# Input normalisation at kernel start: x staged in the dense region, row scale applied by a diagonal matmul, and startup loads reordered

A Trainium2 kernel in raw Bass, reviewed for correctness before it was run.

## The reference

~~~python
import math
import jax, jax.numpy as jnp
from jax import lax
import numpy as np
D_MODEL = 1024
BATCH = 1
SEQ = 512
DEPTH = 1
CHUNK = 64
QBLK = 128
N_HEADS_A = 4
HEAD_DIM_A = 64
V_DIM_A = 2 * HEAD_DIM_A
ATTN_WIDTH = N_HEADS_A * V_DIM_A
CONV_WIDTH = D_MODEL // 2
CONV_K = 31
N_REL_BUCKETS = 32
REL_MAX_DIST = 128
N_GROUPS = 8
EXPERTS_PER_GROUP = 8
N_EXPERTS = N_GROUPS * EXPERTS_PER_GROUP
TOP_K = 2
D_EXPERT = D_MODEL // 2
MOE_BLK = 128
EPS = 1e-6
Q_COLS = N_HEADS_A * 2 * HEAD_DIM_A
K_COLS = N_HEADS_A * 2 * HEAD_DIM_A
V_COLS = ATTN_WIDTH
GLU_COLS = 2 * CONV_WIDTH
GATE_COLS = 2 * D_MODEL
IN_COLS = Q_COLS + K_COLS + V_COLS + GLU_COLS + GATE_COLS
kernel_name = "hybrid_diffattn_conformer_hmoe_block"
def rmsnorm(x, g):
    xf = x.astype(jnp.float32)
    y = xf * lax.rsqrt(jnp.mean(xf * xf, axis=-1, keepdims=True) + EPS)
    return (y * g.astype(jnp.float32)).astype(x.dtype)
def layernorm(x, g, b):
    xf = x.astype(jnp.float32)
    mu = jnp.mean(xf, axis=-1, keepdims=True)
    xc = xf - mu
    y = xc * lax.rsqrt(jnp.mean(xc * xc, axis=-1, keepdims=True) + EPS)
    return (y * g.astype(jnp.float32) + b.astype(jnp.float32)).astype(x.dtype)
def rel_bucket(rel):
    nb = N_REL_BUCKETS // 2
    max_exact = nb // 2
    ret = jnp.where(rel > 0, nb, 0)
    n = jnp.abs(rel)
    nf = jnp.maximum(n, 1).astype(jnp.float32)
    large = max_exact + (jnp.log(nf / max_exact) / math.log(REL_MAX_DIST / max_exact)
                         * (nb - max_exact)).astype(jnp.int32)
    large = jnp.minimum(large, nb - 1)
    return ret + jnp.where(n < max_exact, n, large)
def diff_attention(q, k, v, lam, rel_bias):
    B, S = q.shape[0], q.shape[1]
    nq = S // QBLK
    scale = HEAD_DIM_A ** -0.5
    qb = q.reshape(B, nq, QBLK, N_HEADS_A, 2, HEAD_DIM_A).transpose(1, 0, 2, 3, 4, 5)
    kpos = jnp.arange(S)
    neg = jnp.finfo(jnp.float32).min
    def block(args):
        qblk, i = args
        qpos = i * QBLK + jnp.arange(QBLK)
        s = jnp.einsum('bqhmd,bkhmd->bhmqk', qblk, k).astype(jnp.float32) * scale
        bias = rel_bias.astype(jnp.float32)[rel_bucket(kpos[None, :] - qpos[:, None])]
        s = s + bias.transpose(2, 0, 1)[None, :, None]
        mask = (kpos[None, :] // CHUNK) <= (qpos[:, None] // CHUNK)
        s = jnp.where(mask[None, None, None], s, neg)
        p = jax.nn.softmax(s, axis=-1)
        a = p[:, :, 0] - lam * p[:, :, 1]
        return jnp.einsum('bhqk,bkhv->bqhv', a.astype(v.dtype), v)
    out = lax.map(block, (qb, jnp.arange(nq)))
    return out.transpose(1, 0, 2, 3, 4).reshape(B, S, N_HEADS_A, V_DIM_A)
def causal_depthwise_conv(u, w, b):
    C = u.shape[-1]
    y = lax.conv_general_dilated(u, w[:, None, :].astype(u.dtype), window_strides=(1,),
                                 padding=[(CONV_K - 1, 0)],
                                 dimension_numbers=('NWC', 'WIO', 'NWC'),
                                 feature_group_count=C)
    return y + b.astype(u.dtype)
def hier_moe(h, w_rg, b_rg, w_re, b_re, w_g, w_u, w_d):
    B, S, D = h.shape
    N = B * S
    hf = h.reshape(N, D)
    lg = (hf @ w_rg + b_rg).astype(jnp.float32)
    pg = jax.nn.softmax(lg, axis=-1)
    grp = jnp.argmax(lg, axis=-1)
    pg_top = jnp.take_along_axis(pg, grp[:, None], axis=-1)
    le = (hf @ w_re + b_re).astype(jnp.float32).reshape(N, N_GROUPS, EXPERTS_PER_GROUP)
    le_sel = jnp.take_along_axis(le, grp[:, None, None], axis=1)[:, 0]
    top_v, top_j = lax.top_k(le_sel, TOP_K)
    wts = pg_top * jax.nn.softmax(top_v, axis=-1)
    eid = grp[:, None] * EXPERTS_PER_GROUP + top_j
    A = N * TOP_K
    eid_f = eid.reshape(A)
    tok_f = jnp.repeat(jnp.arange(N), TOP_K)
    w_f = wts.reshape(A)
    order = jnp.argsort(eid_f)
    se, stok, sw = eid_f[order], tok_f[order], w_f[order]
    counts = jax.ops.segment_sum(jnp.ones((A,), jnp.int32), eid_f, num_segments=N_EXPERTS)
    starts = jnp.cumsum(counts) - counts
    pcounts = ((counts + MOE_BLK - 1) // MOE_BLK) * MOE_BLK
    pends = jnp.cumsum(pcounts)
    pstarts = pends - pcounts
    dest = pstarts[se] + (jnp.arange(A) - starts[se])
    P = A + N_EXPERTS * MOE_BLK
    nb = P // MOE_BLK
    row_tok = jnp.full((P,), N, jnp.int32).at[dest].set(stok)
    row_w = jnp.zeros((P,), jnp.float32).at[dest].set(sw)
    blk_e = jnp.minimum(jnp.searchsorted(pends, jnp.arange(nb) * MOE_BLK, side='right'),
                        N_EXPERTS - 1)
    xin = jnp.take(hf, row_tok, axis=0, mode='fill', fill_value=0).reshape(nb, MOE_BLK, D)
    def expert_block(args):
        xb, e = args
        return (jax.nn.silu(xb @ w_g[e]) * (xb @ w_u[e])) @ w_d[e]
    yb = lax.map(expert_block, (xin, blk_e)).reshape(P, D)
    yb = yb * row_w[:, None].astype(yb.dtype)
    out = jnp.zeros((N, D), hf.dtype).at[row_tok].add(yb, mode='drop')
    return out.reshape(B, S, D)
def setup_inputs(seed: int = 0) -> dict:
    key = jax.random.key(seed)
    ks = jax.random.split(key, 26)
    def nrm(k, shape, scale):
        return jax.random.normal(k, shape, jnp.float32) * scale
    L, D = DEPTH, D_MODEL
    return {
        "x": nrm(ks[0], (BATCH, SEQ, D), 1.0),
        "w_in": nrm(ks[1], (L, D, IN_COLS), D ** -0.5),
        "lambda_q1": nrm(ks[2], (L, HEAD_DIM_A), 0.1),
        "lambda_k1": nrm(ks[3], (L, HEAD_DIM_A), 0.1),
        "lambda_q2": nrm(ks[4], (L, HEAD_DIM_A), 0.1),
        "lambda_k2": nrm(ks[5], (L, HEAD_DIM_A), 0.1),
        "g_subln": 1.0 + nrm(ks[6], (L, V_DIM_A), 0.02),
        "rel_bias": nrm(ks[7], (N_REL_BUCKETS, N_HEADS_A), 0.2),
        "w_attn_up": nrm(ks[8], (L, ATTN_WIDTH, D), ATTN_WIDTH ** -0.5),
        "w_dw": nrm(ks[9], (L, CONV_K, CONV_WIDTH), CONV_K ** -0.5),
        "b_dw": nrm(ks[10], (L, CONV_WIDTH), 0.02),
        "g_conv_ln": 1.0 + nrm(ks[11], (L, CONV_WIDTH), 0.02),
        "b_conv_ln": nrm(ks[12], (L, CONV_WIDTH), 0.02),
        "w_conv_pw2": nrm(ks[13], (L, CONV_WIDTH, D), CONV_WIDTH ** -0.5),
        "b_conv_pw2": nrm(ks[14], (L, D), 0.02),
        "w_out": nrm(ks[15], (L, D, D), D ** -0.5),
        "g_mix": 1.0 + nrm(ks[16], (L, D), 0.02),
        "g_ffn": 1.0 + nrm(ks[17], (L, D), 0.02),
        "w_router_group": nrm(ks[18], (L, D, N_GROUPS), D ** -0.5),
        "b_router_group": nrm(ks[19], (L, N_GROUPS), 0.01),
        "w_router_expert": nrm(ks[20], (L, D, N_EXPERTS), D ** -0.5),
        "b_router_expert": nrm(ks[21], (L, N_EXPERTS), 0.01),
        "w_exp_gate": nrm(ks[22], (L, N_EXPERTS, D, D_EXPERT), D ** -0.5),
        "w_exp_up": nrm(ks[23], (L, N_EXPERTS, D, D_EXPERT), D ** -0.5),
        "w_exp_down": nrm(ks[24], (L, N_EXPERTS, D_EXPERT, D), D_EXPERT ** -0.5),
        "g_final": 1.0 + nrm(ks[25], (D,), 0.02),
    }
def reference(x, w_in, lambda_q1, lambda_k1, lambda_q2, lambda_k2, g_subln, rel_bias,
              w_attn_up, w_dw, b_dw, g_conv_ln, b_conv_ln, w_conv_pw2, b_conv_pw2, w_out,
              g_mix, g_ffn, w_router_group, b_router_group, w_router_expert, b_router_expert,
              w_exp_gate, w_exp_up, w_exp_down, g_final):
    B, S, D = x.shape
    o_q = 0
    o_k = o_q + Q_COLS
    o_v = o_k + K_COLS
    o_glu = o_v + V_COLS
    o_gate = o_glu + GLU_COLS
    for l in range(DEPTH):
        lam_init = 0.8 - 0.6 * math.exp(-0.3 * l)
        h = rmsnorm(x, g_mix[l])
        proj = h @ w_in[l]
        q = proj[..., o_q:o_k].reshape(B, S, N_HEADS_A, 2, HEAD_DIM_A)
        k = proj[..., o_k:o_v].reshape(B, S, N_HEADS_A, 2, HEAD_DIM_A)
        v = proj[..., o_v:o_glu].reshape(B, S, N_HEADS_A, V_DIM_A)
        glu = proj[..., o_glu:o_gate]
        gates = jax.nn.sigmoid(proj[..., o_gate:])
        lam = (jnp.exp(jnp.sum(lambda_q1[l].astype(jnp.float32) * lambda_k1[l].astype(jnp.float32)))
               - jnp.exp(jnp.sum(lambda_q2[l].astype(jnp.float32) * lambda_k2[l].astype(jnp.float32)))
               + lam_init)
        o = diff_attention(q, k, v, lam, rel_bias)
        o = rmsnorm(o, g_subln[l]) * (1.0 - lam_init)
        y_attn = o.reshape(B, S, ATTN_WIDTH) @ w_attn_up[l]
        u = glu[..., :CONV_WIDTH] * jax.nn.sigmoid(glu[..., CONV_WIDTH:])
        u = causal_depthwise_conv(u, w_dw[l], b_dw[l])
        u = jax.nn.silu(layernorm(u, g_conv_ln[l], b_conv_ln[l]))
        y_conv = u @ w_conv_pw2[l] + b_conv_pw2[l]
        merged = gates[..., :D] * y_attn + gates[..., D:] * y_conv
        x = x + merged @ w_out[l]
        x = x + hier_moe(rmsnorm(x, g_ffn[l]), w_router_group[l], b_router_group[l],
                         w_router_expert[l], b_router_expert[l],
                         w_exp_gate[l], w_exp_up[l], w_exp_down[l])
    return rmsnorm(x, g_final)
_drawn_inputs = setup_inputs
def setup_inputs(seed=0):
    import zlib
    import numpy as np
    out = dict(_drawn_inputs(seed))
    spreads = {}
    factors = {'g_subln': 10.534,
     'g_conv_ln': 13.082,
     'b_conv_ln': 13.62,
     'b_conv_pw2': 10.194,
     'b_router_group': 25.118,
     'b_router_expert': 30.363,
     'g_final': 7.924,
     'lambda_k2': 2.728,
     'g_ffn': 5.582}
    for name, (base, spread) in spreads.items():
        noise = np.random.default_rng([zlib.crc32(name.encode()), seed]).standard_normal(out[name].shape)
        drawn = base * np.exp(spread * noise) if base else spread * noise
        out[name] = __import__('jax').numpy.asarray(drawn.astype(out[name].dtype))
    for name, factor in factors.items():
        out[name] = (out[name] * factor).astype(out[name].dtype)
    return out
~~~

## The kernel before

This version passed the check below.

Parts that the change does not touch are left out, as marked.

~~~python
import math
from contextlib import ExitStack
import numpy as np
import concourse.bass as bass
from concourse import mybir
F32 = mybir.dt.float32
I32 = mybir.dt.int32
U32 = mybir.dt.uint32
F32R = mybir.dt.float32r
ALU = mybir.AluOpType
ACT = mybir.ActivationFunctionType
X = mybir.AxisListType.X
P = 128
SEQ, D = 512, 1024
T = SEQ // P
KD = D // P
CHUNK = 64
HEADS, HD, VD = 4, 64, 128
CW = 512
KC = CW // P
TAPS = 31
EARLY = (18, 10, 5)
BUCKETS, MAX_DIST = 32, 128
GROUPS, EPG = 8, 8
NE = GROUPS * EPG
DE = 512
BLK = 64
AHEAD = 2
MAXB = 80
MINLOOP = 2 * SEQ // BLK - AHEAD
NW = 512
EPS = 1e-6
LAM_INIT = 0.8 - 0.6 * math.exp(0.0)
NEG = -3.0e38
FAR = 1.0e6
NBANK = 3
VEC_ROWS = [("g_mix", KD), ("b_pw2", KD), ("b_dw", KC), ("g_ln", KC), ("b_ln", KC), ("g_sub", 1)]
VEC, NVEC = {}, 0
# ... lines 39 to 41 left out
CONST = {}
# ... lines 43 to 47 left out
NCONST = _at
def constants():
# ... lines 50 to 59 left out
    put("pos", np.tile(np.arange(BLK), (P, 1)))
    put("block", np.tile(np.arange(MAXB + 1), (P, 1)))
    put("lane8", np.tile(np.arange(EPG), (P, 1)))
# ... lines 63 to 66 left out
    put("ahead_slot", np.tile(BLK * np.arange(AHEAD), (P, 1)))
# ... lines 68 to 77 left out
GLU = [("glu_b", 0), ("glu_a", 0), ("glu_b", 1), ("glu_b", 2), ("glu_a", 1), ("glu_b", 3), ("glu_a", 2), ("glu_a", 3)]
# ... lines 79 to 99 left out
PLAN = plan()
AT = {key: n for n, key in enumerate(PLAN)}
CHUNKS = ["glu_b", "glu_a", "q", "k", "v", "g0", "g1", "g2", "g3", "pw2", "up", "o0", "o1"]
LAST_TILE = {"glu_b": ("glu_b", 3), "glu_a": ("glu_a", 3), "q": ("q", 3), "k": ("k", 3), "v": ("v", 3),
             "g0": ("gate", 3), "g1": ("gate", 7), "g2": ("gate", 11), "g3": ("gate", 15),
             "pw2": ("yc", KD - 1), "up": ("ya", KD - 1), "o0": ("out", 6), "o1": ("out", 7)}
PLACE = {"glu_b": 0, "glu_a": 1, "q": 0, "k": 1, "v": 0, "g0": 1, "g1": 0, "g2": 1, "g3": 0,
         "pw2": 1, "up": 2, "o0": 0, "o1": 1}
NRING = 3
PIECES = GLU + [(name, j) for name in CHUNKS[2:9] for j in range(4)]
PIECE_TILE = [("v", T - 1) if name == "v" else
              ("gate", 4 * int(name[1]) + j) if name[0] == "g" and name[1:].isdigit() else (name, j)
              for name, j in PIECES]
BY_SCALAR = 24
# ... lines 114 to 130 left out
CONV = conv_groups()
CONV_AT = {op: n for n, op in enumerate(op for group in CONV for op in group)}
def block_kernel(nc, a, out):
    def ap(name):
        return a[name]
    y_dram = nc.dram_tensor("expert_rows", [4 * SEQ, D // 2], F32, kind="Internal").ap()
    bias_dram = nc.dram_tensor("bias_rows", [HEADS, 5 * P], F32, kind="Internal").ap()
    with ExitStack() as ctx:
        def sb(name, shape, dt=F32):
            return ctx.enter_context(nc.sbuf_tensor("sb_" + name, shape, dt))
        def overlaid(name, shape):
            with nc.sbuf_tensor("sb_" + name + "_r", shape, F32R) as rounded:
                pass
            return sb(name, shape), rounded
        def ps(name, shape):
            return ctx.enter_context(nc.psum_tensor("ps_" + name, shape, F32))
        def sem(name):
            return ctx.enter_context(nc.semaphore(name))
        consts = sb("consts", [P, NCONST])
        x, x_r = overlaid("x", [P, T, D])
        h2_sb, hT = overlaid("hT", [P, KD, SEQ])
        weights, weights_r = overlaid("weights", [P, 2 * 6, 4, DE])
        v_sb = sb("v_sb", [P, T, CW])
        scratch = sb("scratch", [P, 4096])
        pad = sb("pad", [P, KC, SEQ + TAPS - 1])
        conv = sb("conv", [P, KC, SEQ])
# ... lines 157 to 167 left out
        def const(name, rows=P):
            at, w = CONST[name]
            return consts[0:rows, at:at + w]
        ident = const("ident")
        ring = weights[:, 6:12, :, :].rearrange("p (r a) b c -> p r (a b) c", r=NRING)
        ring_r = weights_r[:, 6:12, :, :].rearrange("p (r a) b c -> p r (a b) c", r=NRING)
        dense = weights[:, 0:6, :, :].rearrange("p a b c -> p (a b c)")
        dense_r = weights_r[:, 0:6, :, :].rearrange("p a b c -> p (a b c)")
        gates = dense[:, 0:16 * SEQ].rearrange("p (m s) -> p m s", s=SEQ)
        w_high = {name: ring_r[:, 2, :, :] for name in CHUNKS[:9]}
        w_high["v"] = dense_r[:, 8 * SEQ:16 * SEQ].rearrange("p (c n) -> p c n", n=NW)
        def high_of(n):
            at = (n % 4) * P
            return w_high[PIECES[n][0]][:, :, at:at + P]
        qT = dense[:, 16 * SEQ:20 * SEQ].rearrange("p (m s) -> p m s", s=SEQ)
        kT = dense[:, 20 * SEQ:24 * SEQ].rearrange("p (m s) -> p m s", s=SEQ)
        w_low = {name: ring_r[:, PLACE[name], :, :] for name in CHUNKS[:9]}
        hT_low = x_r[:, :, :].rearrange("p t d -> p (t d)").rearrange("p (c s) -> p c s", s=SEQ)
        xn = dense[:, 0:T * D].rearrange("p (t d) -> p t d", t=T)
        sig_b = scratch[:, 0:2048].rearrange("p (m s) -> p m s", s=SEQ)
        s_sb = scratch[:, 0:2048].rearrange("p (b m s) -> p b m s", b=2, m=2)
        a_sb = scratch[:, 2048:3072].rearrange("p (b s) -> p b s", b=2)
        aT = scratch[:, 3072:4096].rearrange("p (b s) -> p b s", b=2)
        o_raw = pad[:, :, :].rearrange("p c s -> p (c s)")[:, 0:HEADS * T * VD].rearrange("p (s v) -> p s v", v=VD)
        oT = h2_sb[:, 0:HEADS, :]
        h2 = h2_sb[:, :, :].rearrange("p c s -> p (c s)").rearrange("p (t d) -> p t d", t=T)
        onehot2 = scratch[:, 0:512].rearrange("p (t k s) -> p t k s", t=T, k=2)
        onehot = scratch[:, 512:768].rearrange("p (t s) -> p t s", t=T)
        rows_sb = scratch[:, 768:1280]
        hTb = scratch[:, 1280:1792].rearrange("p (c s) -> p c s", s=P)
        gsig = scratch[:, 2048:2304]
        act = scratch[:, 2304:2560]
        actT = scratch[:, 2560:2816].rearrange("p (c s) -> p c s", s=P)
        y_sb = scratch[:, 2816:3840].rearrange("p (b s) -> p b s", b=2)
        g_fin = g_ffn
        def h2T(t):
            return scratch[:, t * D:(t + 1) * D].rearrange("p (c s) -> p c s", s=P)
        spare = [[v_sb[:, :, :].rearrange("p t n -> p (t n)"), 0], [conv[:, :, :].rearrange("p t n -> p (t n)"), 0],
                 [strip[:, :, :].rearrange("p t n -> p (t n)"), 0]]
        def temp(*shape, rows=P):
# ... lines 208 to 210 left out
            place[1] += n
            if len(shape) == 2:
                view = view.rearrange("p (a b) -> p a b", b=shape[1])
            if len(shape) == 3:
                view = view.rearrange("p (a b c) -> p a b c", b=shape[1], c=shape[2])
            if len(shape) == 4:
                view = view.rearrange("p (a b c d) -> p a b c d", b=shape[1], c=shape[2], d=shape[3])
            return view
# ... lines 219 to 232 left out
        ps_o = ps("o", [P, 512])
        ps_oT = ps("oT", [P, P])
        conv_sum = [ps_s[:, 0, :], ps_s[:, 1, :], ps_t[:, :], ps_o[:, :]]
        ps_gu, ps_rows, ps_hTb = bank
        ps_actT = ps_t
        ps_y, ps_slots = ps_s[:, 0, :], ps_s[:, 1, :]
        in_const, in_small, in_bcast = sem("in_const"), sem("in_small"), sem("in_bcast")
        in_x = [sem(f"in_x{t}") for t in range(T)]
        in_ring = [sem(f"in_ring{i}") for i in range(NRING)]
        in_router = sem("in_router")
        bias_out, in_strip = sem("bias_out"), sem("in_strip")
        tile_done = sem("tile_done")
        bank_out = [sem(f"bank_out{i}") for i in range(NBANK)]
        link_v = sem("link_v")
        link_s = sem("link_s")
        x_sq, x_rms, xn_ready = sem("x_sq"), sem("x_rms"), sem("xn_ready")
        tick_set = sem("tick_set")
        eps_set, conv_step, var_step = sem("eps_set"), sem("conv_step"), sem("var_step")
        vec_ready, hT_high = sem("vec_ready"), sem("hT_high")
        high_s, high_g, w_split = sem("high_s"), sem("high_g"), sem("w_split")
        rb_done, rb_ready = sem("rb_done"), sem("rb_ready")
        lam_sum, lam_exp = sem("lam_sum"), sem("lam_exp")
        pad_zero = sem("pad_zero")
        scores_done = sem("scores_done")
        max_ready, exp_ready = sem("max_ready"), sem("exp_ready")
        a_ready, aT_done, aT_ready = sem("a_ready"), sem("aT_done"), sem("aT_ready")
        o_done, o_copied, o_sq = sem("o_done"), sem("o_copied"), sem("o_sq")
        o_mean, o_rms, on_ready = sem("o_mean"), sem("o_rms"), sem("on_ready")
        xc_ready, sq_ready = sem("xc_ready"), sem("sq_ready")
        ln_ready, u_ready = sem("ln_ready"), sem("u_ready")
        gate_ready, merged = sem("gate_ready"), sem("merged")
# ... lines 264 to 284 left out
        def cols(n):
            col[0] += n
            assert col[0] <= 512
            return small[:, col[0] - n:col[0]]
        ssq, rms, rstd = cols(T), cols(T), cols(T)
        lam_dot, lam_e, neg_lam, gsub = cols(2), cols(2), cols(1), cols(1)
        nmax, esum, eratio = cols(4), cols(2 * HEADS * T), cols(2)
# ... lines 292 to 303 left out
        ln = sb("ln", [P, SEQ])
        eps_col = small[:, 511:512]
        w_in = ap("w_in")[0].rearrange("(c p) n -> p c n", p=P)
        OQ, OK, OV, OG = 0, 512, 1024, 1536
        chunk_src = {
# ... lines 309 to 311 left out
        for j in range(4):
            at = OG + 2 * CW + j * NW
            chunk_src[f"g{j}"] = w_in[:, :, at:at + NW]
        w_out = ap("w_out")[0].rearrange("(c p) n -> p c n", p=P)
        chunk_src["o0"], chunk_src["o1"] = w_out[:, :, 0:NW], w_out[:, :, NW:D]
        def of_parity(b):
            return slice(b % 2, b % 2 + 1) if isinstance(b, int) else bass.ds(b & 1, 1)
        def place(b, i, n=1):
            if isinstance(b, int):
# ... lines 321 to 327 left out
        def chunk_ready(eng, name):
            before = [c for c in CHUNKS[:CHUNKS.index(name)] if PLACE[c] == PLACE[name]]
            eng.wait_ge(in_ring[PLACE[name]], 16 * (len(before) + 1))
        def tile_ready(eng, kind, m):
            eng.wait_ge(tile_done, AT[kind, m] + 1)
        def copied(kind, m):
            return bank_out[AT[kind, m] % NBANK]
        def tile_out(eng, kind, m):
            eng.wait_ge(copied(kind, m), AT[kind, m] // NBANK + 1)
        def bank_of(kind, m):
            return bank[AT[kind, m] % NBANK]
        STEPS = HEADS * T
        block = ctx.enter_context(nc.Block())
        @block.sync
        def _(sp):
            for t in range(T):
                sp.dma_start(x[:, t, :], ap("x")[0, t * P:(t + 1) * P, :]).then_inc(in_x[t], 16)
            sp.wait_ge(in_const, 16)
            sp.wait_ge(in_small, 16 * (len(VEC_ROWS) + 2))
            for n, name in enumerate(CHUNKS):
                before = [c for c in CHUNKS[:n] if PLACE[c] == PLACE[name]]
                if name == "up":
                    tile_ready(sp, *PIECE_TILE[-1])
                elif before:
                    tile_ready(sp, *LAST_TILE[before[-1]])
                if name in ("up", "pw2"):
                    src = ap("w_attn_up" if name == "up" else "w_conv_pw2")[0].rearrange("(c p) n -> p c n", p=P)
                    sp.dma_start(chunk(name), src).then_inc(in_ring[PLACE[name]], 16)
                else:
                    sp.dma_start(chunk(name), chunk_src[name]).then_inc(in_ring[PLACE[name]], 16)
                if name == "q":
                    sp.dma_start(g_ffn[:, :], ap("g_ffn")[0].partition_broadcast(P)).then_inc(in_router, 16)
                    sp.dma_start(b_r[:, 0:GROUPS], ap("b_router_group")[0].partition_broadcast(P)).then_inc(in_router, 16)
                    sp.dma_start(b_r[:, GROUPS:], ap("b_router_expert")[0].partition_broadcast(P)).then_inc(in_router, 16)
                    sp.dma_start(w_r[:, :, 0:GROUPS],
                                 ap("w_router_group")[0].rearrange("(p c) n -> p c n", c=KD)).then_inc(in_router, 16)
                    sp.dma_start(w_r[:, :, GROUPS:],
                                 ap("w_router_expert")[0].rearrange("(p c) n -> p c n", c=KD)).then_inc(in_router, 16)
            wg = ap("w_exp_gate")[0].rearrange("e (p h c) f -> e h p c f", h=2, c=4)
            wu = ap("w_exp_up")[0].rearrange("e (p h c) f -> e h p c f", h=2, c=4)
            wd = ap("w_exp_down")[0].rearrange("e (h j p) n -> e h p j n", h=2, p=P)
            def load_sixth(b, i, e):
                dst = weights[:, place(b, i), :, :]
                if i < 4:
                    dst = dst.rearrange("p a c n -> p (a c) n")
                    src = (wg, wu)[i % 2][e, i // 2].rearrange("e p c f -> (e p) c f")
                else:
                    dst = dst.rearrange("p a (j q) n -> p (a j) (q n)", j=2)
                    src = wd[e, i - 4].rearrange("e p j n -> (e p) j n")
                sp.dma_start(dst, src).then_inc(in_w[i], 16)
            for t in range(T):
                sp.dma_start(x[:, t, :], ap("x")[0, t * P:(t + 1) * P, :]).then_inc(in_x[t], 16)
            zero, one = slice(0, 1), slice(1, 2)
            sp.wait_ge(scores_done, STEPS)
# ... lines 382 to 396 left out
            sp.wait_ge(listed, 1)
            sp.dma_start(g_fin[:, :], ap("g_final").partition_broadcast(P)).then_inc(in_gfin, 16)
            nblk = sp.value_load(count_i[0:1, 0:1], min_val=MINLOOP, max_val=MAXB - AHEAD)
            with sp.Fori(0, nblk) as i:
# ... lines 401 to 421 left out
        def _(pool):
# ... lines 423 to 425 left out
            def split(n):
# ... lines 427 to 429 left out
                if n < BY_SCALAR:
                    pool.wait_ge(high_s, n + 1)
                else:
                    chunk_ready(pool, name)
                    tile_ready(pool, *place_user(n))
                    pool.tensor_copy(high, raw).then_inc(high_g, 1)
                    pool.wait_ge(high_g, n + 1 - BY_SCALAR)
                pool.tensor_tensor(w_low[name][:, :, j * P:(j + 1) * P], raw, high.bitcast(F32), ALU.subtract).then_inc(w_split, 1)
            for n in range(len(PIECES)):
                split(n)
                if n == 2:
                    pool.wait_ge(rb_ready, 2)
                    pool.dma_start(bias_dram, scratch[0:HEADS, 0:5 * P]).then_inc(bias_out, 16)
                if n == 3:
                    pool.wait_ge(bias_out, 16)
                    for h in range(HEADS):
                        row = bias_dram[h, 0:SEQ]
                        pool.dma_start(strip[:, h, :],
                                       bass.AP(tensor=row.tensor, offset=row.offset, ap=[[1, P], [1, SEQ]]))\
                            .then_inc(in_strip, 16)
            def scatter(b, parity):
# ... lines 451 to 453 left out
                pool.indirect_dma_start(
                    out=y_dram, out_offset=bass.IndirectOffsetOnAxis(ap=idx[:, parity:parity + 1], axis=0),
                    in_=y_sb[:, parity, :], in_offset=None, bounds_check=4 * SEQ - 1,
                    oob_is_err=False).then_inc(y_out[parity], 16)
            def release(b, parity, count):
# ... lines 459 to 466 left out
            nblk = pool.value_load(count_i[0:1, 0:1], min_val=MINLOOP, max_val=MAXB - AHEAD)
            with pool.Fori(0, nblk // 2) as i:
                scatter(2 * i + 2, 0)
                release(2 * i + 1, 1, i + 1)
                scatter(2 * i + 3, 1)
                release(2 * i + 2, 0, i + 2)
            with pool.If((nblk & 1) > 0):
                scatter(nblk + (AHEAD - 1), 0)
        @block.scalar
        def _(act_e):
            n_link = [0]
            def link(ins):
                n_link[0] += 1
                ins.then_inc(link_s, 1)
                act_e.wait_ge(link_s, n_link[0])
            act_e.dma_start(consts[:, :], ap("consts")).then_inc(in_const, 16)
            at = 0
            for name, rows in VEC_ROWS:
                src = {"g_mix": "g_mix", "b_pw2": "b_conv_pw2", "b_dw": "b_dw", "g_ln": "g_conv_ln",
                       "b_ln": "b_conv_ln", "g_sub": "g_subln"}[name]
                act_e.dma_start(rows29[at:at + rows, :], ap(src)[0].rearrange("(r p) -> r p", p=P)).then_inc(in_small, 16)
                at += rows
            act_e.dma_start(taps_row[:, :], ap("w_dw")[0]).then_inc(in_small, 16)
            act_e.dma_start(rb_sb[:, :], ap("rel_bias")).then_inc(in_small, 16)
            for j, name in enumerate(("lambda_q1", "lambda_k1", "lambda_q2", "lambda_k2")):
                act_e.dma_start(lam_in[:, j, :], ap(name)[0].partition_broadcast(P)).then_inc(in_bcast, 16)
            act_e.wait_ge(eps_set, 1)
            for t in range(T):
                act_e.wait_ge(x_sq, t + 1)
                act_e.activation(rms[:, t:t + 1], ssq[:, t:t + 1], ACT.Sqrt, bias=eps_col).then_inc(x_rms, 1)
            act_e.wait_ge(rb_done, 1)
            act_e.activation(scratch[0:HEADS, 0:512], ps_s[0:HEADS, 0, :], ACT.Copy).then_inc(rb_ready, 1)
            act_e.activation(scratch[0:HEADS, 512:640], ps_s[0:HEADS, 1, 0:P], ACT.Copy).then_inc(rb_ready, 1)
            def high_part(n):
                name, j = PIECES[n]
                chunk_ready(act_e, name)
                if place_user(n):
                    tile_ready(act_e, *place_user(n))
                act_e.activation(high_of(n), chunk(name)[:, :, j * P:(j + 1) * P], ACT.Copy).then_inc(high_s, 1)
            act_e.wait_ge(vec_ready, 1)
            for c in range(KD):
                tile_ready(act_e, "xT", c)
                act_e.activation(hT[:, c, :], bank_of("xT", c)[:, :], ACT.Copy,
                                 scale=vec[:, VEC["g_mix"] + c:VEC["g_mix"] + c + 1]).then_inc(hT_high, 1)
                if c == 5:
                    high_part(0)
            for n in range(1, 4):
                high_part(n)
            act_e.wait_ge(bias_out, 16)
            for n, (name, m) in enumerate(GLU):
                if name == "glu_b":
                    tile_ready(act_e, "glu_b", m)
                    act_e.activation(sig_b[:, m, :], bank_of("glu_b", m)[:, :], ACT.Sigmoid)\
                        .then_inc(copied("glu_b", m), 1)
                high_part(4 + n)
            act_e.wait_ge(lam_sum, 2)
            act_e.activation(lam_e, lam_dot, ACT.Exp).then_inc(lam_exp, 1)
            for m in range(HEADS):
                tile_ready(act_e, "q", m)
                act_e.activation(qT[:, m, :], bank_of("q", m)[:, :], ACT.Copy, scale=HD ** -0.5)\
                    .then_inc(copied("q", m), 1)
                high_part(12 + m)
            for m in range(HEADS):
                tile_ready(act_e, "k", m)
                act_e.activation(kT[:, m, :], bank_of("k", m)[:, :], ACT.Copy).then_inc(copied("k", m), 1)
                for n in range(16, 20) if m == 0 else ():
                    high_part(n)
            for t in range(T):
                tile_ready(act_e, "v", t)
                act_e.activation(v_sb[:, t, :], bank_of("v", t)[:, :], ACT.Copy).then_inc(copied("v", t), 1)
                for n in range(20, 24) if t == 0 else ():
                    high_part(n)
            def exps(s):
                act_e.wait_ge(max_ready, s + 1)
                n = P * (s % T + 1)
                for m in range(2):
                    j = 2 * (s % 2) + m
                    act_e.activation(s_sb[:, s % 2, m, 0:n], s_sb[:, s % 2, m, 0:n], ACT.Exp,
                                     bias=nmax[:, j:j + 1], accum_out=esum[:, 2 * s + m:2 * s + m + 1])\
                        .then_inc(exp_ready, 1)
            def copy_aT(s):
# ... lines 548 to 552 left out
            def keep_o(s):
                act_e.wait_ge(o_done, s + 1)
                act_e.activation(o_raw[:, s, :], ps_o[:, 0:P], ACT.Copy).then_inc(o_copied, 1)
                if s >= 2:
                    act_e.wait_ge(o_sq, s - 1)
                act_e.activation(osq_junk[:, s % 2, :], ps_o[:, 0:P], ACT.Square,
                                 scale=VD ** -0.5, accum_out=osq[:, s:s + 1]).then_inc(o_sq, 1)
            for s in range(STEPS + 1):
                if s >= 1:
# ... lines 562 to 564 left out
                if s == STEPS - 1:
                    for c in range(KC):
                        act_e.wait_ge(ln_ready, c + 1)
                        act_e.activation(conv[:, c, :], conv[:, c, :], ACT.Silu,
                                         scale=vec[:, VEC["g_ln"] + c:VEC["g_ln"] + c + 1],
                                         bias=vec[:, VEC["b_ln"] + c:VEC["b_ln"] + c + 1]).then_inc(u_ready, 1)
                if s < STEPS:
                    tile_ready(act_e, "gate", s)
# ... lines 573 to 586 left out
            act_e.wait_ge(o_mean, 1)
            act_e.activation(orms, osq, ACT.Sqrt, bias=eps_col).then_inc(o_rms, 1)
            for m in range(KD):
                for g in (m + KD, m):
# ... lines 591 to 596 left out
            for t in range(T):
                tile_out(act_e, "out", 2 * t)
                tile_out(act_e, "out", 2 * t + 1)
                act_e.activation(h2[:, t, :], x[:, t, :], ACT.Square, scale=D ** -0.5,
                                 accum_out=ssq2[:, t:t + 1]).then_inc(x2_sq, 1)
                act_e.wait_ge(x2_sq, t + 1)
                act_e.activation(rms2[:, t:t + 1], ssq2[:, t:t + 1], ACT.Sqrt, bias=eps_col).then_inc(x2_rms, 1)
                if t:
                    copy_h2T(t - 1)
# ... lines 606 to 628 left out
            for t in range(T):
                act_e.wait_ge(z_ready, t + 1)
                act_e.activation(h2[:, t, :], x[:, t, :], ACT.Square, scale=D ** -0.5,
                                 accum_out=ssq3[:, t:t + 1]).then_inc(z_sq, 1)
                act_e.wait_ge(z_sq, t + 1)
                act_e.activation(rms3[:, t:t + 1], ssq3[:, t:t + 1], ACT.Sqrt, bias=eps_col).then_inc(z_rms, 1)
        @block.vector
        def _(dve):
            n_link = [0]
            def link(ins):
                n_link[0] += 1
                ins.then_inc(link_v, 1)
                dve.wait_ge(link_v, n_link[0])
            dve.memset(small[:, 511:512], EPS).then_inc(eps_set, 1)
            def square_x(t):
                dve.wait_ge(in_x[t], 16)
                dve.tensor_tensor_reduce(out=xn[:, t, :], in0=x[:, t, :], in1=x[:, t, :], scale=1.0 / D, scalar=0.0,
                                         op0=ALU.mult, op1=ALU.add, accum_out=ssq[:, t:t + 1]).then_inc(x_sq, 1)
            def scale_x(t):
                dve.wait_ge(x_rms, t + 1)
                link(dve.reciprocal(rstd[:, t:t + 1], rms[:, t:t + 1]))
                dve.tensor_scalar(xn[:, t, :], x[:, t, :], rstd[:, t:t + 1], None, ALU.mult).then_inc(xn_ready, 1)
            square_x(0)
            for t in range(1, T):
                square_x(t)
                scale_x(t - 1)
            scale_x(T - 1)
            tile_ready(dve, "vec", 0)
            link(dve.tensor_copy(vec[:, :], bank_of("vec", 0)[:, 0:NVEC]))
            dve.tensor_scalar(gsub, vec[:, VEC["g_sub"]:VEC["g_sub"] + 1], 1.0 - LAM_INIT, None, ALU.mult)\
                .then_inc(vec_ready, 1)
            dve.tensor_copy(taps[:, :, :], bank_of("vec", 0)[:, P:P + KC * 32].rearrange("p (c k) -> p c k", k=32)[:, :, 0:TAPS])\
                .then_inc(copied("vec", 0), 1)
            for c in range(KD):
                dve.wait_ge(hT_high, c + 1)
                dve.scalar_tensor_tensor(out=hT_low[:, c, :], in0=bank_of("xT", c)[:, :],
                                         scalar=vec[:, VEC["g_mix"] + c:VEC["g_mix"] + c + 1], in1=hT[:, c, :].bitcast(F32),
                                         op0=ALU.mult, op1=ALU.subtract).then_inc(copied("xT", c), 1)
            dve.wait_ge(in_bcast, 64)
            for j in range(2):
                dve.tensor_tensor_reduce(out=lam_in[:, 2 * j, :], in0=lam_in[:, 2 * j, :], in1=lam_in[:, 2 * j + 1, :],
                                         scale=1.0, scalar=0.0, op0=ALU.mult, op1=ALU.add,
                                         accum_out=lam_dot[:, j:j + 1]).then_inc(lam_sum, 1)
            def conv_products(group):
                for k, c in group:
                    if k:
                        dst = conv[:, c, :] if k == TAPS - 1 else conv_sum[c]
                        dve.wait_ge(conv_step, CONV_AT[k - 1, c] + 1)
                        dve.scalar_tensor_tensor(out=dst, in0=pad[:, c, k:k + SEQ], scalar=taps[:, c, k:k + 1],
                                                 in1=conv_sum[c], op0=ALU.mult, op1=ALU.add).then_inc(conv_step, 1)
                    else:
                        tile_out(dve, "glu_a", c)
                        dve.tensor_scalar(conv_sum[c], pad[:, c, 0:SEQ], taps[:, c, 0:1],
# ... lines 682 to 699 left out
            link(dve.tensor_tensor(neg_lam, lam_e[:, 1:2], lam_e[:, 0:1], ALU.subtract))
            link(dve.tensor_scalar(neg_lam, neg_lam, -LAM_INIT, None, ALU.add))
            conv_products(CONV[KC - 1])
            for h in range(HEADS):
# ... lines 704 to 786 left out
            for t in range(T):
                dve.wait_ge(in_x[t], 32)
                for half in range(2):
                    tile_ready(dve, "out", 2 * t + half)
# ... lines 791 to 802 left out
            NR = GROUPS + NE
# ... lines 804 to 836 left out
            link(dve.tensor_scalar(eblk, eblk, const("ahead", NE), 0.0, ALU.subtract, ALU.max))
            dve.tensor_scalar(eblk_b, const("ones", NE), eblk, None, ALU.mult).then_inc(nblk_ready, 1)
            dve.wait_ge(rank_done, 1)
            link(dve.tensor_tensor(onehot, over(ranks[:, :, 0], BLK), pos4, ALU.is_equal))
            dve.tensor_tensor(onehot, onehot, over(hot_sum[:, :, 0], BLK), ALU.mult).then_inc(hot_b, 1)
            dve.wait_ge(start_done, 1)
            link(dve.tensor_scalar(eend, ps_t[0:NE, 128:129], 0.0, None, ALU.add))
            dve.tensor_scalar(table_m, const("block", NE)[:, 0:MAXB], eend, None, ALU.is_ge).then_inc(table_in, 1)
            link(dve.tensor_copy(count_i[0:1, 0:1], ps_t[0:1, 192:193]))
            link(dve.tensor_scalar(first_slot, ps_t[:, 64:64 + NE], float(BLK), float(AHEAD * BLK), ALU.mult, ALU.add))
# ... lines 847 to 857 left out
            for k in range(2):
                link(dve.tensor_tensor(hot_e[:, k], hot_e[:, k], rank, ALU.mult))
                link(dve.tensor_reduce(slot_of.rearrange("p (t k) -> p t k", k=2)[:, :, k], hot_e[:, k], X, ALU.add))
            dve.tensor_scalar(dest, slot_of, -float(BLK), None, ALU.add).then_inc(loop_v, 2)
            def prepare_slots():
                blocks64 = const("block").unsqueeze(1).to_broadcast([P, 2 * T, MAXB + 1])
# ... lines 864 to 888 left out
            def next_onehot(before, after):
                dve.wait_ge(loop_v, before)
                dve.tensor_tensor(hot_k, over(dest, BLK), pos8, ALU.is_equal).then_inc(loop_v, 1)
                dve.wait_ge(loop_v, after)
                dve.tensor_scalar(dest, dest, -float(BLK), None, ALU.add).then_inc(loop_v, 1)
                dve.tensor_tensor(onehot, onehot2[:, :, 0, :], onehot2[:, :, 1, :], ALU.add).then_inc(hot_b, 1)
            dve.wait_ge(rows_done, 1)
# ... lines 896 to 918 left out
            with dve.Fori(0, nblk) as i:
                block_vector(i + AHEAD, slots[:, AHEAD:][:, bass.ds(i, 1)])
            yb = dense[:, 0:T * 2048].rearrange("p (t k d) -> p t k d", t=T, k=2)
            def add_experts(t):
                dve.wait_ge(in_y[t], 16)
                for k in range(2):
                    ins = dve.scalar_tensor_tensor(out=x[:, t, :], in0=yb[:, t, k, :], scalar=wts[:, 2 * t + k:2 * t + k + 1],
                                                   in1=x[:, t, :], op0=ALU.mult, op1=ALU.add)
                    if k == 0:
                        link(ins)
                    else:
                        ins.then_inc(z_ready, 1)
            def final_norm(t):
# ... lines 932 to 943 left out
        def _(pe):
            mm = pe.matmul
            def open_tile(kind, m):
                n = AT[kind, m]
# ... lines 948 to 950 left out
            def columns(kind, m, name, j, src):
                dst = open_tile(kind, m)
                w = chunk(name)
                k = src.shape[1]
                for c in range(k):
                    last = mm(dst[:, :], w[:, c, j * P:(j + 1) * P], src[:, c, :], start=c == 0, stop=c == k - 1)
                last.then_inc(tile_done, 1)
            def split_columns(kind, m, n):
                dst = open_tile(kind, m)
                name, j = PIECES[n]
                pe.wait_ge(w_split, n + 1)
                low, high = w_low[name][:, :, j * P:(j + 1) * P], high_of(n)
                passes = [(high, hT), (low, hT), (high, hT_low)]
                for i, (w, rows) in enumerate(passes):
                    for c in range(KD):
                        last = mm(dst[:, :], w[:, c, :], rows[:, c, :],
                                  start=i + c == 0, stop=i == 2 and c == KD - 1)
                last.then_inc(tile_done, 1)
            pe.wait_ge(in_const, 16)
            pe.wait_ge(in_small, 16 * (len(VEC_ROWS) + 2))
            dst = open_tile("vec", 0)
            pe.transpose(dst[:, 0:NVEC], rows29[:, :], ident[0:NVEC, 0:NVEC])
            for c in range(KC):
                last = pe.transpose(dst[:, P + 32 * c:P + 32 * c + TAPS], taps_row[:, c * P:(c + 1) * P],
                                    ident[0:TAPS, 0:TAPS])
            last.then_inc(tile_done, 1)
            at, w = CONST["bucket"]
            mm(ps_s[0:HEADS, 0, :], rb_sb[:, :], consts[0:BUCKETS, at:at + SEQ], start=True, stop=True)
            mm(ps_s[0:HEADS, 1, 0:P], rb_sb[:, :], consts[0:BUCKETS, at + SEQ:at + w], start=True, stop=True)\
                .then_inc(rb_done, 1)
            pe.wait_ge(xn_ready, T)
            for c in range(KD):
                dst = open_tile("xT", c)
                for t in range(T):
                    last = pe.transpose(dst[:, t * P:(t + 1) * P], xn[:, t, c * P:(c + 1) * P], ident)
                last.then_inc(tile_done, 1)
            for c in range(KD):
                tile_out(pe, "xT", c)
            for n, (name, m) in enumerate(GLU):
                split_columns(name, m, n)
            pe.wait_ge(in_strip, 16 * HEADS)
            for h in range(HEADS):
                dst = open_tile("strip", h)
                mm(dst[:, :], const("flip"), strip[:, h, :], start=True, stop=True).then_inc(tile_done, 1)
            for name in ("q", "k"):
                for m in range(KC):
                    split_columns(name, m, PIECES.index((name, m)))
            pe.wait_ge(w_split, PIECES.index(("v", 3)) + 1)
            for t in range(T):
                dst = open_tile("v", t)
                for i, (rows, w) in enumerate([(hT, w_high["v"]), (hT, w_low["v"]), (hT_low, w_high["v"])]):
                    for c in range(KD):
                        last = mm(dst[:, :], rows[:, c, t * P:(t + 1) * P], w[:, c, :],
                                  start=i + c == 0, stop=i == 2 and c == KD - 1)
                last.then_inc(tile_done, 1)
            def scores(s):
# ... lines 1007 to 1009 left out
                if s:
                    pe.wait_ge(max_ready, s)
                else:
                    pe.wait_ge(conv_step, KC * TAPS)
                n = P * (i + 1)
                for m in range(2):
                    last = mm(ps_s[:, m, 0:n], qT[m * HD:(m + 1) * HD, h, i * P:(i + 1) * P],
                              kT[m * HD:(m + 1) * HD, h, 0:n], start=True, stop=True)
                last.then_inc(scores_done, 1)
            def transpose_a(s):
# ... lines 1020 to 1022 left out
                for j in range(s % T + 1):
                    last = pe.transpose(ps_t[:, j * P:(j + 1) * P], a_sb[:, s % 2, j * P:(j + 1) * P], ident)
                last.then_inc(aT_done, 1)
            def products(s):
# ... lines 1027 to 1030 left out
                for j in range(i + 1):
                    tile_out(pe, "v", j)
                    last = mm(ps_o[:, 0:P], aT[:, s % 2, j * P:(j + 1) * P],
                              v_sb[:, j, h * VD:(h + 1) * VD], start=j == 0, stop=j == i)
                last.then_inc(o_done, 1)
# ... lines 1036 to 1074 left out
            NR = GROUPS + NE
# ... lines 1076 to 1122 left out
            mm(ps_t[0:NE, 128:129], ident[0:NE, 0:NE], eblk, start=False, stop=True)
            mm(ps_t[0:1, 192:193], eblk, ones[0:NE, 0:1], start=True, stop=True).then_inc(start_done, 1)
            pe.wait_ge(table_in, 1)
            mm(ps_oT[0:1, 0:MAXB], ones[0:NE, 0:1], table_m, start=True, stop=True).then_inc(table_done, 1)
            def slot_rows():
                pe.wait_ge(slots_in, 1)
# ... lines 1129 to 1190 left out
_INS = ["x", "w_in", "lambda_q1", "lambda_k1", "lambda_q2", "lambda_k2", "g_subln", "rel_bias", "w_attn_up", "w_dw",
        "b_dw", "g_conv_ln", "b_conv_ln", "w_conv_pw2", "b_conv_pw2", "w_out", "g_mix", "g_ffn", "w_router_group",
        "b_router_group", "w_router_expert", "b_router_expert", "w_exp_gate", "w_exp_up", "w_exp_down", "g_final"]
def kernel(**inputs):
# ... lines 1195 to 1198 left out
    for name in _INS:
        v = np.ascontiguousarray(inputs[name])
        arrays[f"in_{name}"] = v
        a[name] = nc.dram_tensor(f"in_{name}", v.shape, mybir.dt.from_np(v.dtype), kind="ExternalInput").ap()
    arrays["in_consts"] = constants()
    a["consts"] = nc.dram_tensor("in_consts", (P, NCONST), F32, kind="ExternalInput").ap()
    out = nc.dram_tensor("out_0", (1, SEQ, D), F32, kind="ExternalOutput").ap()
# ... lines 1206 to 1209 left out
~~~

## The change

The change shortens the start of the kernel. x is loaded into `x_in`, the sums of squares are divided between VectorE and ScalarE, and the reciprocal RMS is applied inside the transposing matmul through `rstd_diag`, so the four full-width scalings disappear. The constants arrive in two loads so that the identity comes first, and the weight loads no longer wait for the small loads. A dummy `Sqrt` brings in its activation table early, and the first weight rounding moves forward among the xT copies.

~~~diff
--- before.py
+++ after.py
@@ -182,9 +182,10 @@
         qT = dense[:, 16 * SEQ:20 * SEQ].rearrange("p (m s) -> p m s", s=SEQ)
         kT = dense[:, 20 * SEQ:24 * SEQ].rearrange("p (m s) -> p m s", s=SEQ)
         w_low = {name: ring_r[:, PLACE[name], :, :] for name in CHUNKS[:9]}
         hT_low = x_r[:, :, :].rearrange("p t d -> p (t d)").rearrange("p (c s) -> p c s", s=SEQ)
-        xn = dense[:, 0:T * D].rearrange("p (t d) -> p t d", t=T)
+        x_in = dense[:, 0:T * D].rearrange("p (t d) -> p t d", t=T)
+        rstd_diag = scratch[:, 2048:2048 + T * P].rearrange("p (t q) -> p t q", q=P)
         sig_b = scratch[:, 0:2048].rearrange("p (m s) -> p m s", s=SEQ)
         s_sb = scratch[:, 0:2048].rearrange("p (b m s) -> p b m s", b=2, m=2)
         a_sb = scratch[:, 2048:3072].rearrange("p (b s) -> p b s", b=2)
         aT = scratch[:, 3072:4096].rearrange("p (b s) -> p b s", b=2)
@@ -244,9 +245,9 @@
         tile_done = sem("tile_done")
         bank_out = [sem(f"bank_out{i}") for i in range(NBANK)]
         link_v = sem("link_v")
         link_s = sem("link_s")
-        x_sq, x_rms, xn_ready = sem("x_sq"), sem("x_rms"), sem("xn_ready")
+        x_sq, x_sq_s, x_rms, diag_ready, table_set = sem("x_sq"), sem("x_sq_s"), sem("x_rms"), sem("diag_ready"), sem("table_set")
         tick_set = sem("tick_set")
         eps_set, conv_step, var_step = sem("eps_set"), sem("conv_step"), sem("var_step")
         vec_ready, hT_high = sem("vec_ready"), sem("hT_high")
         high_s, high_g, w_split = sem("high_s"), sem("high_g"), sem("w_split")
@@ -340,11 +341,9 @@
         block = ctx.enter_context(nc.Block())
         @block.sync
         def _(sp):
             for t in range(T):
-                sp.dma_start(x[:, t, :], ap("x")[0, t * P:(t + 1) * P, :]).then_inc(in_x[t], 16)
-            sp.wait_ge(in_const, 16)
-            sp.wait_ge(in_small, 16 * (len(VEC_ROWS) + 2))
+                sp.dma_start(x_in[:, t, :], ap("x")[0, t * P:(t + 1) * P, :]).then_inc(in_x[t], 16)
             for n, name in enumerate(CHUNKS):
                 before = [c for c in CHUNKS[:n] if PLACE[c] == PLACE[name]]
                 if name == "up":
                     tile_ready(sp, *PIECE_TILE[-1])
@@ -478,22 +477,31 @@
             def link(ins):
                 n_link[0] += 1
                 ins.then_inc(link_s, 1)
                 act_e.wait_ge(link_s, n_link[0])
-            act_e.dma_start(consts[:, :], ap("consts")).then_inc(in_const, 16)
+            act_e.dma_start(consts[:, 0:P], ap("consts")[:, 0:P]).then_inc(in_const, 16)
             at = 0
             for name, rows in VEC_ROWS:
                 src = {"g_mix": "g_mix", "b_pw2": "b_conv_pw2", "b_dw": "b_dw", "g_ln": "g_conv_ln",
                        "b_ln": "b_conv_ln", "g_sub": "g_subln"}[name]
                 act_e.dma_start(rows29[at:at + rows, :], ap(src)[0].rearrange("(r p) -> r p", p=P)).then_inc(in_small, 16)
                 at += rows
             act_e.dma_start(taps_row[:, :], ap("w_dw")[0]).then_inc(in_small, 16)
             act_e.dma_start(rb_sb[:, :], ap("rel_bias")).then_inc(in_small, 16)
+            act_e.dma_start(consts[:, P:], ap("consts")[:, P:]).then_inc(in_const, 16)
             for j, name in enumerate(("lambda_q1", "lambda_k1", "lambda_q2", "lambda_k2")):
                 act_e.dma_start(lam_in[:, j, :], ap(name)[0].partition_broadcast(P)).then_inc(in_bcast, 16)
             act_e.wait_ge(eps_set, 1)
-            for t in range(T):
-                act_e.wait_ge(x_sq, t + 1)
+            act_e.activation(rms[:, 0:1], eps_col, ACT.Sqrt, bias=eps_col).then_inc(table_set, 1)
+            act_e.wait_ge(table_set, 1)
+            for t in range(T):
+                if t % 2 == 0:
+                    act_e.wait_ge(in_x[t + 1], 16)
+                    act_e.activation(x[:, t + 1, :], x_in[:, t + 1, :], ACT.Square, scale=D ** -0.5,
+                                     accum_out=ssq[:, t + 1:t + 2]).then_inc(x_sq_s, 1)
+                    act_e.wait_ge(x_sq, t // 2 + 1)
+                else:
+                    act_e.wait_ge(x_sq_s, t // 2 + 1)
                 act_e.activation(rms[:, t:t + 1], ssq[:, t:t + 1], ACT.Sqrt, bias=eps_col).then_inc(x_rms, 1)
             act_e.wait_ge(rb_done, 1)
             act_e.activation(scratch[0:HEADS, 0:512], ps_s[0:HEADS, 0, :], ACT.Copy).then_inc(rb_ready, 1)
             act_e.activation(scratch[0:HEADS, 512:640], ps_s[0:HEADS, 1, 0:P], ACT.Copy).then_inc(rb_ready, 1)
@@ -507,9 +515,9 @@
             for c in range(KD):
                 tile_ready(act_e, "xT", c)
                 act_e.activation(hT[:, c, :], bank_of("xT", c)[:, :], ACT.Copy,
                                  scale=vec[:, VEC["g_mix"] + c:VEC["g_mix"] + c + 1]).then_inc(hT_high, 1)
-                if c == 5:
+                if c == 2:
                     high_part(0)
             for n in range(1, 4):
                 high_part(n)
             act_e.wait_ge(bias_out, 16)
@@ -641,19 +649,19 @@
                 dve.wait_ge(link_v, n_link[0])
             dve.memset(small[:, 511:512], EPS).then_inc(eps_set, 1)
             def square_x(t):
                 dve.wait_ge(in_x[t], 16)
-                dve.tensor_tensor_reduce(out=xn[:, t, :], in0=x[:, t, :], in1=x[:, t, :], scale=1.0 / D, scalar=0.0,
+                dve.tensor_tensor_reduce(out=x[:, t, :], in0=x_in[:, t, :], in1=x_in[:, t, :], scale=1.0 / D, scalar=0.0,
                                          op0=ALU.mult, op1=ALU.add, accum_out=ssq[:, t:t + 1]).then_inc(x_sq, 1)
-            def scale_x(t):
+            def diag_x(t):
                 dve.wait_ge(x_rms, t + 1)
                 link(dve.reciprocal(rstd[:, t:t + 1], rms[:, t:t + 1]))
-                dve.tensor_scalar(xn[:, t, :], x[:, t, :], rstd[:, t:t + 1], None, ALU.mult).then_inc(xn_ready, 1)
+                dve.tensor_scalar(rstd_diag[:, t, :], ident, rstd[:, t:t + 1], None, ALU.mult).then_inc(diag_ready, 1)
             square_x(0)
-            for t in range(1, T):
-                square_x(t)
-                scale_x(t - 1)
-            scale_x(T - 1)
+            square_x(2)
+            dve.wait_ge(in_const, 16)
+            for t in range(T):
+                diag_x(t)
             tile_ready(dve, "vec", 0)
             link(dve.tensor_copy(vec[:, :], bank_of("vec", 0)[:, 0:NVEC]))
             dve.tensor_scalar(gsub, vec[:, VEC["g_sub"]:VEC["g_sub"] + 1], 1.0 - LAM_INIT, None, ALU.mult)\
                 .then_inc(vec_ready, 1)
@@ -965,9 +973,9 @@
                     for c in range(KD):
                         last = mm(dst[:, :], w[:, c, :], rows[:, c, :],
                                   start=i + c == 0, stop=i == 2 and c == KD - 1)
                 last.then_inc(tile_done, 1)
-            pe.wait_ge(in_const, 16)
+            pe.wait_ge(in_const, 32)
             pe.wait_ge(in_small, 16 * (len(VEC_ROWS) + 2))
             dst = open_tile("vec", 0)
             pe.transpose(dst[:, 0:NVEC], rows29[:, :], ident[0:NVEC, 0:NVEC])
             for c in range(KC):
@@ -977,13 +985,13 @@
             at, w = CONST["bucket"]
             mm(ps_s[0:HEADS, 0, :], rb_sb[:, :], consts[0:BUCKETS, at:at + SEQ], start=True, stop=True)
             mm(ps_s[0:HEADS, 1, 0:P], rb_sb[:, :], consts[0:BUCKETS, at + SEQ:at + w], start=True, stop=True)\
                 .then_inc(rb_done, 1)
-            pe.wait_ge(xn_ready, T)
+            pe.wait_ge(diag_ready, T)
             for c in range(KD):
                 dst = open_tile("xT", c)
                 for t in range(T):
-                    last = pe.transpose(dst[:, t * P:(t + 1) * P], xn[:, t, c * P:(c + 1) * P], ident)
+                    last = mm(dst[:, t * P:(t + 1) * P], x_in[:, t, c * P:(c + 1) * P], rstd_diag[:, t, :], start=True, stop=True)
                 last.then_inc(tile_done, 1)
             for c in range(KD):
                 tile_out(pe, "xT", c)
             for n, (name, m) in enumerate(GLU):
~~~

## The check

The check is the build for the chip, then a run in the instruction-level simulator with its race detector on. The run must end, and the outputs must be finite and agree with the reference within bounds. The ways it can end:

A. it passes
B. a data race: two accesses to the same memory (SBUF, PSUM or DRAM) that nothing orders, a PSUM bank conflict among them
C. a semaphore race: a wait that different increments can meet, or an increment or clear that is not ordered with a wait and can change what the wait sees
D. deadlock or hang: instructions wait on each other for ever, whether the build finds the cycle, the simulator stops, or the run times out
E. NaN or inf turns up in an output or on the way
F. wrong values: finite, but they differ from the reference by more than the check allows
G. a read of memory that was never written or still holds another tile's data, or an access out of bounds
H. the build refuses the kernel: no space, an operand or instruction that the hardware rules do not allow, or a check of the builder such as low-precision accumulation
I. the chip stops the program with an error

## The review, before the run

**Transposing matmul.** `mm(dst, x_in[:, t, c*P:(c+1)*P], rstd_diag[:, t, :])` gives out[i,q] = x[q,i]·rstd[q], which is the scaled transpose. Both operands are fp32, and each sum has one nonzero term. The four `start=True` writes use disjoint columns of one bank. A later start clears bits and not data, so nothing is lost.

**Sums of squares.**
- VectorE does t = 0 and 2 with 1/D. ScalarE does t = 1 and 3 with `scale=D ** -0.5`, which is 1/32 squared. The two agree.
- ScalarE waits `x_sq` for 1 then 2, and `x_sq_s` for 1 then 2, matching two increments each.
- `x_rms` reaches 4 and `diag_ready` reaches 4 = T.
- Each of these semaphores is raised by one engine in program order.

**`x_in` (dense 0:4096).**
- PE reaches the data through `diag_ready`, `x_rms` and the waits on `in_x`, split between VectorE and ScalarE.
- Its later overwriter `gates` waits on a gate tile, after all xT matmuls. `x_sq` covers VectorE's reads.
- `w_high["v"]` starts at 4096 and does not overlap.

**`x` as junk, then `hT_low`.** ScalarE's writes to `x[:, 1]` and `x[:, 3]` precede its `x_rms` increments through `x_sq_s`. VectorE waits `x_rms` 4 before writing `hT_low`. The reload of x comes after the dense tiles, and `in_x` at 32 is ordered behind the waits for 16.

**`rstd_diag` (scratch 2048:2560).** The early bias rows use 0:640 and `sig_b` uses 0:2048. `a_sb` reuses the place only in the attention steps, long after xT.

**Deadlock.** PE finishes vec and rb before `diag_ready`. ScalarE finishes the square roots before `rb_done`. VectorE builds the diagonals before it waits for vec. Moving `high_part(0)` to c == 2 needs the glu_b load, which SP now issues at once. No cycle appears.

**SP waits removed.** The chunks go to ring slots that nothing else uses this early. PE keeps its own waits, 32 on `in_const` and 128 on `in_small`.

**Least trusted: `in_const`.** It now has two producers, `consts[:, 0:P]` and `consts[:, P:]`. Both are issued from the ScalarE queue, with eight small loads between them, and no wait separates the two. PE's `wait_ge(in_const, 32)` takes the full total and is sound.

VectorE's new `dve.wait_ge(in_const, 16)` takes half the total while both loads may be in flight. The DMA page of the Trainium skill says the count is made of separate engine completions. A later transfer's early completions can therefore fill an earlier transfer's threshold, and issuing from one queue does not order completion. Sixteen can be eight from each load, or sixteen from the second alone.

The next use is `dve.tensor_scalar(rstd_diag[:, t, :], ident, ...)`, which reads the identity, apparently the first load's columns. `x_rms` does not help, because ScalarE's square roots never wait on `in_const`. PE's wait for 32 comes back to VectorE only at `tile_ready(dve, "vec", 0)`, after all four diagonals.

The visible code elsewhere avoids this form. `in_x` has one semaphore per tile, `in_small` and `in_bcast` are waited on at their totals, and `in_ring` is refilled only after use. A detector that treats loads of one queue as finishing in order would accept the wait, and that is the main route to a pass. Otherwise the ambiguous wait is reported first, or the unordered identity read as a data race. The values would probably be right, since the identity load is issued much earlier.

**Smaller doubt.** The offset of `ident` inside `consts` is not shown. If it is not at 0, the early read is unordered under any detector.

Chances: A 0.33, B 0.08, C 0.51, D 0.02, E 0.01, F 0.02, G 0.02, H 0.01, I 0.00.

Forecast: C.

## The result

The version failed with a semaphore race.

~~~text
SemaphoreRace: DVE (I-970) waits for semaphore $100 in_const >= 16, which can be met by Activation (I-465) (incremented it to 16) and also by Activation (I-474) (incremented it to 32): on hardware the wait may pass after either.
~~~

## The repair

A later version passed the same check. Against the failing version:

~~~diff
--- before.py
+++ after.py
@@ -231,19 +231,19 @@
         bank = [ps(f"proj{i}", [P, 512]) for i in range(NBANK)]
         ps_s = ps("scores", [P, 2, 512])
         ps_t = ps("aT", [P, 512])
         ps_o = ps("o", [P, 512])
         ps_oT = ps("oT", [P, P])
         conv_sum = [ps_s[:, 0, :], ps_s[:, 1, :], ps_t[:, :], ps_o[:, :]]
         ps_gu, ps_rows, ps_hTb = bank
         ps_actT = ps_t
         ps_y, ps_slots = ps_s[:, 0, :], ps_s[:, 1, :]
-        in_const, in_small, in_bcast = sem("in_const"), sem("in_small"), sem("in_bcast")
+        in_const, in_const2, in_small, in_bcast = sem("in_const"), sem("in_const2"), sem("in_small"), sem("in_bcast")
         in_x = [sem(f"in_x{t}") for t in range(T)]
         in_ring = [sem(f"in_ring{i}") for i in range(NRING)]
         in_router = sem("in_router")
         bias_out, in_strip = sem("bias_out"), sem("in_strip")
         tile_done = sem("tile_done")
         bank_out = [sem(f"bank_out{i}") for i in range(NBANK)]
         link_v = sem("link_v")
         link_s = sem("link_s")
         x_sq, x_sq_s, x_rms, diag_ready, table_set = sem("x_sq"), sem("x_sq_s"), sem("x_rms"), sem("diag_ready"), sem("table_set")
@@ -481,19 +481,19 @@
             act_e.dma_start(consts[:, 0:P], ap("consts")[:, 0:P]).then_inc(in_const, 16)
             at = 0
             for name, rows in VEC_ROWS:
                 src = {"g_mix": "g_mix", "b_pw2": "b_conv_pw2", "b_dw": "b_dw", "g_ln": "g_conv_ln",
                        "b_ln": "b_conv_ln", "g_sub": "g_subln"}[name]
                 act_e.dma_start(rows29[at:at + rows, :], ap(src)[0].rearrange("(r p) -> r p", p=P)).then_inc(in_small, 16)
                 at += rows
             act_e.dma_start(taps_row[:, :], ap("w_dw")[0]).then_inc(in_small, 16)
             act_e.dma_start(rb_sb[:, :], ap("rel_bias")).then_inc(in_small, 16)
-            act_e.dma_start(consts[:, P:], ap("consts")[:, P:]).then_inc(in_const, 16)
+            act_e.dma_start(consts[:, P:], ap("consts")[:, P:]).then_inc(in_const2, 16)
             for j, name in enumerate(("lambda_q1", "lambda_k1", "lambda_q2", "lambda_k2")):
                 act_e.dma_start(lam_in[:, j, :], ap(name)[0].partition_broadcast(P)).then_inc(in_bcast, 16)
             act_e.wait_ge(eps_set, 1)
             act_e.activation(rms[:, 0:1], eps_col, ACT.Sqrt, bias=eps_col).then_inc(table_set, 1)
             act_e.wait_ge(table_set, 1)
             for t in range(T):
                 if t % 2 == 0:
                     act_e.wait_ge(in_x[t + 1], 16)
                     act_e.activation(x[:, t + 1, :], x_in[:, t + 1, :], ACT.Square, scale=D ** -0.5,
@@ -968,19 +968,20 @@
                 name, j = PIECES[n]
                 pe.wait_ge(w_split, n + 1)
                 low, high = w_low[name][:, :, j * P:(j + 1) * P], high_of(n)
                 passes = [(high, hT), (low, hT), (high, hT_low)]
                 for i, (w, rows) in enumerate(passes):
                     for c in range(KD):
                         last = mm(dst[:, :], w[:, c, :], rows[:, c, :],
                                   start=i + c == 0, stop=i == 2 and c == KD - 1)
                 last.then_inc(tile_done, 1)
-            pe.wait_ge(in_const, 32)
+            pe.wait_ge(in_const, 16)
+            pe.wait_ge(in_const2, 16)
             pe.wait_ge(in_small, 16 * (len(VEC_ROWS) + 2))
             dst = open_tile("vec", 0)
             pe.transpose(dst[:, 0:NVEC], rows29[:, :], ident[0:NVEC, 0:NVEC])
             for c in range(KC):
                 last = pe.transpose(dst[:, P + 32 * c:P + 32 * c + TAPS], taps_row[:, c * P:(c + 1) * P],
                                     ident[0:TAPS, 0:TAPS])
             last.then_inc(tile_done, 1)
             at, w = CONST["bucket"]
             mm(ps_s[0:HEADS, 0, :], rb_sb[:, :], consts[0:BUCKETS, at:at + SEQ], start=True, stop=True)
~~~

## Which parts matter

Each of these was run through the same check:

- only the part of the repair at lines 240 to 240 (from `in_const, in_small, in_bcast = sem("in_const"), sem("in_small"), sem("`) of the failing version: failed with a semaphore race, as before
- the repair without its part at lines 490 to 490 (from `act_e.dma_start(consts[:, P:], ap("consts")[:, P:]).then_inc(in_const,`) of the failing version: failed with a semaphore race, as before
- the repair without its part at lines 977 to 977 (from `pe.wait_ge(in_const, 32)`) of the failing version: deadlocked ("DeadlockException: Deadlock detected! / simulate(): machine quiescent with 22 timeline(s) still parked — deadlock: /   core 0 I-1000: parked on DeviceAcquire { device: Engine { engine: DVE, component: WAIT_STAGE }, role: OTHER, parts: DeviceParts { mask: 65535, mode: 0 } }")

## Why

**The fault.** The change splits one load of the constants into two and lets both raise one semaphore. `act_e.dma_start(consts[:, 0:P], ap("consts")[:, 0:P]).then_inc(in_const, 16)` comes first. Then come six vector loads, the taps load and the relative-bias load. Then comes `act_e.dma_start(consts[:, P:], ap("consts")[:, P:]).then_inc(in_const, 16)`. No wait of the ScalarE stream stands between the two.

VectorE gets a new wait, `dve.wait_ge(in_const, 16)`, before the diagonals read `ident`. The total is now 32, so 16 is an intermediate value. It does not say which load supplied the count.

**The message.** `Activation (I-465)` and `Activation (I-474)` lie nine apart. The eight small loads between the two constant loads fit that distance if the DMA starts are numbered consecutively, which the print does not state. In the simulated run the first load brought the semaphore to 16 and the second to 32. The checker objects because nothing orders the second load's increment behind VectorE's wait or behind the first load's increment. Such an order would exist if the second load were issued only after VectorE's wait had passed.

The version before the change had one visible load on `in_const`, and both SP and PE waited for its full 16. PE's later `pe.wait_ge(in_const, 32)` was also a full total, and the message does not name it.

**The repair.** It has three parts, and they work together.

- Line 240 declares `in_const2`. Alone it changes no increment and no wait, and that run failed as before.
- Line 490 moves the second load to `in_const2`. This removes the ambiguity: the only increment left on `in_const` is the identity load's, so 16 is its total. With this part left out, the same class of race returned.
- Line 977 replaces PE's wait for 32 by a wait for 16 on each semaphore. Without it, `in_const` stops at 16.

The deadlock of that last run can be followed in code order. PE's wait for 32 stands before its `vec` transposes. VectorE's `tile_ready(dve, "vec", 0)` stands after the diagonals and needs the `vec` tile. PE stays parked at its wait, so VectorE parks for `vec`, and the other engines' dependent work stops. The quoted text shows a parked DVE timeline. It does not print PE's, so this chain is read from the code.

This cures the fault and does not merely quiet the check. VectorE still starts after the first load alone, and its wait now names that load. PE still waits for both loads.

Lines that have nothing to do with the fault stand unchanged in the version that passed: `x_in`, the diagonal matmul, the divided sums of squares, the early `Sqrt`, the removed SP waits and `high_part(0)` at `c == 2`.

**Not settled.** Making VectorE wait for 32 on the shared semaphore should also remove the ambiguity, but it would give up the early start (not run). The offset of `ident` is in omitted lines. The passing version, where VectorE is ordered behind the first load only, is consistent with `ident` lying in columns 0 to P. Whether the failing version's values were right was not shown, since the check stopped at the race.

## On a chip

It could do harm: the Trainium skill's DMA page says that two DMAs in flight on one semaphore can fill a threshold before the first has fully landed, and reports stale reads from this on trn2. Here VectorE could build `rstd_diag` from an identity that is only partly loaded, which would corrupt `hT`. No chip run of this kernel is shown, and the identity's lead of eight small loads probably makes the event rare.

## The review in hindsight

The forecast was right, for the reason the tool gives. The deciding step was to compare each wait with its total: "VectorE's new `dve.wait_ge(in_const, 16)` takes half the total while both loads may be in flight." The review also cleared PE's wait for 32, and it checked that `x_rms` and `tile_ready(dve, "vec", 0)` do not order the early identity read.

One detail is too strong: "Sixteen can be eight from each load, or sixteen from the second alone." The DMA page also says that an engine's semaphore write lands after every earlier write from that engine, and that a ring's descriptors are consumed in order. Both loads span 128 partitions and are issued from the ScalarE queue, so by the page's rule each uses all 16 engines. An engine's increment for the second load then follows its writes for the first. Sixteen from the second alone would mean that the first had landed everywhere. The mixed count, such as eight from each, is the dangerous one, and it suffices for the argument.

The chance left for a pass rested mainly on a detector that trusts queue order. The message shows that this one does not.

## What to carry to other kernels

When one load is split into several so that a consumer can start early, list every increment on its semaphore and compare each wait with the total in flight. A wait for less than that total does not name a load, even when the loads leave one queue in order. Give each separately awaited load that can be in flight with another its own semaphore, and change every other waiter in the same edit. The run without line 977 shows that a stale total can become a deadlock.
